# A change to a kernel

A Trainium2 kernel in raw Bass. Each change is traced through the code before it is run; then its result is given, and at the end why.

## The inputs

From the reference program:

~~~python
D_MODEL = 1024
BATCH = 1
SEQ = 512
DEPTH = 2
N_MIXERS = 2
N_Q_HEADS = 16
N_KV_HEADS = 2
HEAD_DIM = 64
QKV_DIM = (N_Q_HEADS + 2 * N_KV_HEADS) * HEAD_DIM
WINDOW = 128
ATTN_BLOCK = 128
N_REL_BUCKETS = 32
REL_MAX_DISTANCE = 128
CONV_DIM = D_MODEL
CONV_WIDTH = 3
N_GROUPS = 4
EXPERTS_PER_GROUP = 8
N_EXPERTS = N_GROUPS * EXPERTS_PER_GROUP
TOP_K_IN_GROUP = 2
EXPERT_FF = 512
MOE_BLOCK = 128
RMS_EPS = 1e-5
N_ATTN_LAYERS = (DEPTH + 1) // 2
N_CONV_LAYERS = DEPTH // 2
kernel_name = "hybrid_swa_shortconv_hmoe"
_drawn_inputs = setup_inputs
def setup_inputs(seed: int = 0) -> dict:
    key = jax.random.key(seed)
    ks = jax.random.split(key, 24)
    f32 = jnp.float32
    nrm = lambda k, shape, s: (jax.random.normal(k, shape, f32) * s)
    D = D_MODEL
    return {
        "x": nrm(ks[0], (BATCH, SEQ, D), 1.0),
        "norm_mix": 1.0 + nrm(ks[1], (DEPTH, D), 0.02),
        "norm_ffn": 1.0 + nrm(ks[2], (DEPTH, D), 0.02),
        "final_norm": 1.0 + nrm(ks[3], (D,), 0.02),
        "rel_bias": nrm(ks[4], (N_REL_BUCKETS, N_Q_HEADS), 0.5),
        "attn_w_qkv": nrm(ks[5], (N_ATTN_LAYERS, D, QKV_DIM), D ** -0.5),
        "attn_b_qkv": nrm(ks[6], (N_ATTN_LAYERS, QKV_DIM), 0.02),
        "attn_w_o": nrm(ks[7], (N_ATTN_LAYERS, N_Q_HEADS * HEAD_DIM, D), (N_Q_HEADS * HEAD_DIM) ** -0.5),
        "attn_b_o": nrm(ks[8], (N_ATTN_LAYERS, D), 0.02),
        "attn_sinks": nrm(ks[9], (N_ATTN_LAYERS, N_Q_HEADS), 1.0),
        "conv_w_in": nrm(ks[10], (N_CONV_LAYERS, D, 3 * CONV_DIM), D ** -0.5),
        "conv_w": nrm(ks[11], (N_CONV_LAYERS, CONV_WIDTH, CONV_DIM), CONV_WIDTH ** -0.5),
        "conv_w_out": nrm(ks[12], (N_CONV_LAYERS, CONV_DIM, D), CONV_DIM ** -0.5),
        "moe_w_group": nrm(ks[13], (DEPTH, D, N_GROUPS), D ** -0.5),
        "moe_b_group": nrm(ks[14], (DEPTH, N_GROUPS), 0.01),
        "moe_w_expert": nrm(ks[15], (DEPTH, D, N_EXPERTS), D ** -0.5),
        "moe_b_expert": nrm(ks[16], (DEPTH, N_EXPERTS), 0.01),
        "moe_w_gate_up": nrm(ks[17], (DEPTH, N_EXPERTS, D, 2 * EXPERT_FF), D ** -0.5),
        "moe_w_down": nrm(ks[18], (DEPTH, N_EXPERTS, EXPERT_FF, D), EXPERT_FF ** -0.5),
    }
def setup_inputs(seed=0):
    import zlib
    import numpy as np
    out = dict(_drawn_inputs(seed))
    spreads = {}
    factors = {}
    for name, (base, spread) in spreads.items():
        noise = np.random.default_rng([zlib.crc32(name.encode()), seed]).standard_normal(out[name].shape)
        drawn = base * np.exp(spread * noise) if base else spread * noise
        out[name] = __import__('jax').numpy.asarray(drawn.astype(out[name].dtype))
    for name, factor in factors.items():
        out[name] = (out[name] * factor).astype(out[name].dtype)
    return out
~~~

## The kernel

This version passes the check below. Parts that the changes do not touch are left out, as marked.

~~~python
from contextlib import ExitStack
import concourse.bass as bass
from concourse import mybir
P = 128
F32R = mybir.dt.float32r
F32 = mybir.dt.float32
I32 = mybir.dt.int32
U32 = mybir.dt.uint32
ALU = mybir.AluOpType
ACT = mybir.ActivationFunctionType
X = mybir.AxisListType.X
BLOCK = 64
# ... lines 13 to 30 left out
def build_trunk(nc, x, norm_mix, norm_ffn, final_norm, rel_bias, w_qkv, b_qkv, w_o, b_o, sinks,
                w_in, conv_w, w_out, w_group, b_group, w_expert, b_expert, w_gate_up, w_down, out):
    _, T, D = x.shape
    TT, DT = T // P, D // P
    L, E = w_gate_up.shape[0], w_gate_up.shape[1]
    FF = w_down.shape[2]
    FT = FF // P
    NG = w_group.shape[2]
    EG = E // NG
    H = sinks.shape[1]
    HD = 64
    KV = (w_qkv.shape[2] - H * HD) // (2 * HD)
    HG = H // KV
    GP = 8
    NR = GP + E
    ROUNDS = T // BLOCK
    HALF = D // 2
# ... lines 48 to 52 left out
    with ExitStack() as ctx:
        def sb(name, shape, dt=F32):
            return ctx.enter_context(nc.sbuf_tensor(name, shape, dt))
        def sem(name):
            return ctx.enter_context(nc.semaphore(name))
# ... lines 58 to 63 left out
        with ExitStack() as first:
            plain = {k: first.enter_context(nc.sbuf_tensor(k, shape, F32)) for k, shape in shared.items()}
        rounded = {k: sb(k + "_parts", shape, F32R) for k, shape in shared.items()}
        big, small, xr, xt, arena = (plain[k] for k in shared)
        h = sb("h", [P, TT, D])
        gain = sb("gain", [P, D])
        ident = sb("ident", [P, P])
# ... lines 71 to 86 left out
        ps = [ctx.enter_context(nc.psum_tensor(f"ps{i}", [P, 512], F32)) for i in range(8)]
# ... lines 88 to 106 left out
        scores = cut(2, HG, 2 * P)
# ... lines 108 to 118 left out
        rden = cut(3, HG)
# ... lines 120 to 129 left out
        def parts(a):
            return bass.AP(tensor=rounded[a.tensor.name], offset=a.offset, ap=[list(x) for x in a.ap])
        xt_low = xr[:].rearrange("p t (d c) -> p d t c", c=P)
        spare = small[:].rearrange("p s a b -> p (s a b)")
# ... lines 134 to 149 left out
        x_high = cut(TT, D)
# ... lines 151 to 176 left out
        query_in = sem("query_in")
# ... lines 178 to 184 left out
        h_biased = sem("h_biased")
        values_ready = sem("values_ready")
        h_ready = sem("h_ready")
        squares = sem("squares")
# ... lines 189 to 194 stand in the diff
        keys_ready = sem("keys_ready")
        xt_even = sem("xt_even")
# ... lines 197 to 200 left out
        qk_ps = sem("qk_ps")
        qk_ready = sem("qk_ready")
        score_ps = sem("score_ps")
        score_ready = sem("score_ready")
# ... lines 205 to 207 left out
        pT_ps = sem("pT_ps")
        pT_ready = sem("pT_ready")
        o_ps = sem("o_ps")
        rden_ready = sem("rden_ready")
        scaled_dve = sem("scaled_dve")
        scaled_act = sem("scaled_act")
        wo_high = sem("wo_high")
        wo_split = sem("wo_split")
        values_ps = sem("values_ps")
        oT_high = sem("oT_high")
        oT_ready = sem("oT_ready")
        mix_ps = sem("mix_ps")
        mix_used = sem("mix_used")
        gates_ps = sem("gates_ps")
        c_ready = sem("c_ready")
        conv_ready = sem("conv_ready")
        logits_ps = sem("logits_ps")
# ... lines 225 to 229 left out
        x_high_ready = sem("x_high_ready")
# ... lines 231 to 233 left out
        class Stage:
            def __init__(self, tag):
# ... lines 236 to 239 left out
                self.gu_done = sem(f"gu_done_{tag}")
# ... lines 241 to 244 left out
                self.down_done = sem(f"down_done_{tag}")
                self.row_ready = [sem(f"row_ready{j}_{tag}") for j in range(2)]
                self.scattered = [sem(f"scattered{j}_{tag}") for j in range(2)]
        main = [Stage(f"m{l}") for l in range(L)]
# ... lines 249 to 251 left out
        QUARTERS = 4
        QC = D // QUARTERS
# ... lines 254 to 279 stand in the diff
            w = big[:, q % BIG_SLOTS].rearrange("p a b -> p (a b)")[:, 0:DT * 3 * QC].rearrange(
                "p (a n) -> p a n", n=QC)[:, :, j * P - q * QC:(j + 1) * P - q * QC]
            return w, spare[:, j % 2 * CONV_W:(j % 2 + 1) * CONV_W].rearrange("p (a n) -> p a n", n=P)
        def out_weights(k):
            at = 2 * CONV_W + k * D if k < 2 else (k - 2) * D
            return big[:, QUARTERS % BIG_SLOTS, k, :], spare[:, at:at + D]
        def out_weights_wait(eng, k):
            if k >= 2:
                eng.wait_ge(gates_ps, DT - 1 if k < 5 else DT)
        block = ctx.enter_context(nc.Block())
        @block.sync
        def _(sp):
            def load_experts_over(l):
                sp.wait_ge(route_ready, l + 1)
                most = sp.value_load(fullest[0:1, 0:1], min_val=0, max_val=T)
                with sp.If(most > BLOCK):
                    with sp.Fori(1, ROUNDS) as r:
                        with sp.If(most > r * BLOCK):
# ... lines 298 to 305 left out
                            sp.wait_ge(over[l].down_done, r * E)
# ... lines 307 to 310 left out
                    sp.nop()
                with sp.Else():
# ... lines 313 to 320 stand in the diff
                        if n < RING:
                            sp.wait_ge(*early_free[n])
                        else:
                            before, used = divmod(n - RING, PIECES)
                            if used < 4:
                                sp.wait_ge(main[l].gu_done, 4 * before + used + 1)
                            else:
                                sp.wait_ge(main[l].down_done, 2 * before + used - 4 + 1)
# ... lines 329 to 332 left out
                        sp.dma_start(ring[l][n % RING], w).then_inc(ring_in[n % RING], 16)
# ... lines 334 to 357 left out
            sp.dma_start(br[:, 0:NG], b_group[0:1, :].to_broadcast([P, NG])).then_inc(router_in[0], 16)
            sp.dma_start(br[:, GP:NR], b_expert[0:1, :].to_broadcast([P, E])).then_inc(router_in[0], 16)
            load_experts(0)
            load_experts_over(0)
            for q in range(QUARTERS):
                if q == 1:
                    load_rows(0)
                dst = big[:, q % BIG_SLOTS].rearrange("p a b -> p (a b)")[:, 0:DT * 3 * QC].rearrange(
                    "p (k g n) -> p k g n", k=DT, g=3)
                if q < BIG_SLOTS:
                    sp.wait_ge(*[(main[0].down_done, E - 2), (main[0].gu_done, 2 * E - 1)][q])
                else:
                    sp.wait_ge(gates_ps, (q - BIG_SLOTS + 1) * QC // P)
                for g in range(3):
                    sp.dma_start(dst[:, :, g, :], w_in[0, :, g * D + q * QC:g * D + (q + 1) * QC]
                                 .rearrange("(k p) n -> p k n", p=P)).then_inc(conv_in[q % 2], 16)
            sp.wait_ge(gates_ps, (QUARTERS - BIG_SLOTS + 1) * QC // P)
            sp.dma_start(big[:, QUARTERS % BIG_SLOTS], w_out[0].rearrange("(k p) n -> p k n", p=P)).then_inc(w_out_in, 16)
# ... lines 376 to 378 left out
            for t in range(TT):
                sp.wait_ge(xr_ready, 4 * TT + t + 1)
                sp.dma_start(out[0, t * P:(t + 1) * P, :], xr[:, t, :]).then_inc(out_done, 16)
            sp.wait_ge(out_done, 16 * TT)
        @block.gpsimd
        def _(pool):
            nc.gpsimd.memset(eps[:], RMS_EPS).then_inc(eps_ready, 1)
            nc.gpsimd.memset(ident[:], 0.0).then_inc(pool_step, 1)
# ... lines 387 to 398 left out
            w, high = key_value_weights()
            pool.wait_ge(kv_in, 16)
            for v in range(2):
                cols = slice(v * KV * HD, (v + 1) * KV * HD)
                nc.gpsimd.tensor_copy(parts(high[:, :, cols]), w[:, :, cols]).then_inc(kv_high, 1)
# ... lines 404 to 417 stand in the diff
            def scatter(S, l, j, i):
                pool.wait_ge(S.row_ready[j], i + 1)
# ... lines 420 to 422 left out
                    in_=y_rows[:, j, :], in_offset=None,
                    bounds_check=2 * NONE - 1, oob_is_err=False).then_inc(S.scattered[j], 16)
# ... lines 425 to 430 stand in the diff
                        .then_inc(x_split, 1)
                with pool.Fori(0, PAIRS) as i:
# ... lines 433 to 454 left out
        def _(act):
            def load_gain(i):
                src = [norm_mix[0:1, :], norm_ffn[0:1, :], norm_mix[1:2, :], norm_ffn[1:2, :],
                       final_norm.rearrange("(a d) -> a d", a=1)][i]
                act.dma_start(gain[:], src.to_broadcast([P, D])).then_inc(gain_in, 16)
            def load_router(l):
                act.dma_start(wr[:, :, 0:NG], w_group[l].rearrange("(p k) n -> p k n", p=P)).then_inc(router_in[l], 16)
                act.dma_start(wr[:, :, GP:NR], w_expert[l].rearrange("(p k) n -> p k n", p=P)).then_inc(router_in[l], 16)
                act.dma_start(br[:, 0:NG], b_group[l:l + 1, :].to_broadcast([P, NG])).then_inc(router_in[l], 16)
                act.dma_start(br[:, GP:NR], b_expert[l:l + 1, :].to_broadcast([P, E])).then_inc(router_in[l], 16)
            def root(i, t):
# ... lines 466 to 472 stand in the diff
                                     accum_out=ss[:, t:t + 1]).then_inc(squares, 1)
                act.wait_ge(squares, TT * i + t + 1)
                if i > 0:
                    act.wait_ge(xr_ready, TT * (i - 1) + t + 1)
                nc.scalar.activation(rstd[:, t:t + 1], ss[:, t:t + 1], ACT.Sqrt,
                                     bias=eps[:], scale=1.0 / D).then_inc(root_ready, 1)
            def take_turned(i, t):
                if i in (0, 2):
                    if i == 2 and t == 0:
                        act.wait_ge(h_ready, 2)
                    for half in range(2):
                        act.wait_ge(xt_ps, 8 * i + 2 * t + half + 1)
                        nc.scalar.activation(parts(xt[:, 4 * half:4 * half + 4, t * P:(t + 1) * P]),
                                             ps[(2 * t + half) % 4][:].rearrange("p (a b) -> p a b", b=P), ACT.Copy)\
                            .then_inc(xt_high, 1)
                    return
# ... lines 489 to 495 stand in the diff
                        take_turned(i, t - 1)
                    root(i, t)
                    if t >= 1 and i in (0, 2):
                        take_turned(i, t - 1)
                if i < 4:
                    take_turned(i, TT - 1)
                    act.wait_ge(xr_ready, TT * (i + 1))
                if i in (0, 2):
                    load_gain(i + 1)
# ... lines 505 to 508 left out
            def split_high(w, high):
# ... lines 510 to 516 stand in the diff
            act.wait_ge(qk_ready, 1)
            nc.scalar.activation(keys[HD:P, 0, :], keys[0:HD, 0, :], ACT.Copy)
            nc.scalar.activation(keys[0:HD, 1, :], keys[HD:P, 1, :], ACT.Copy).then_inc(keys_ready, 1)
# ... lines 520 to 550 stand in the diff
                    att_exp(u + 1)
# ... lines 552 to 559 stand in the diff
                act.wait_ge(shift_ready, 2 * l + 2)
                nc.scalar.activation(rt[:, :, 20:21], rt[:, :, 20:21], ACT.Exp).then_inc(exp_ready, 1)
            def take_picked(S, i):
                act.wait_ge(S.gathered, i * 3 + 1)
                for half in range(2):
                    nc.scalar.activation(picked[:, half * HALF:(half + 1) * HALF], ps[half][:], ACT.Copy)\
# ... lines 566 to 588 left out
            def experts(l):
# ... lines 590 to 597 left out
                with act.If(most > BLOCK):
# ... lines 599 to 607 left out
                        act.nop()
# ... lines 609 to 615 stand in the diff
            def split_conv(j):
# ... lines 617 to 619 left out
                if j >= 2:
                    act.wait_ge(gates_ps, j - 1)
# ... lines 622 to 652 left out
        def _(pe):
            def turn_tile(i, t):
                pe.wait_ge(xr_ready, TT * i + t + 1)
                for half in range(2):
                    f = 2 * t + half
                    if f >= 4:
                        pe.wait_ge(xt_odd if half else xt_even, TT * i + (f - 4) // 2 + 1)
                    for a in range(4):
                        d = half * 4 + a
                        mm = nc.tensor.transpose(ps[f % 4][:, a * P:(a + 1) * P],
                                                 xr[:, t, d * P:(d + 1) * P], ident[:])
                    mm.then_inc(xt_ps, 1)
                if t == TT - 1:
                    pe.wait_ge(xt_even, TT * (i + 1))
                    pe.wait_ge(xt_odd, TT * (i + 1))
# ... lines 668 to 670 left out
            def split_product(bank, left, left_low, right, right_low, start, stop):
                for a, b in ((left, right), (left, right_low), (left_low, right)):
                    mm = nc.tensor.matmul(bank, parts(a), parts(b), start=start and a is left and b is right,
                                          stop=stop and a is left_low)
                return mm
# ... lines 676 to 682 left out
            w, high = key_value_weights()
            for v in range(2):
                pe.wait_ge(kv_split, v + 1)
                cols = slice(v * KV * HD, (v + 1) * KV * HD)
                for k in range(DT):
# ... lines 688 to 708 stand in the diff
                        pe.wait_ge(score_ready, 8 * (u - 1) + hh + 4)
                    j, half = (g * HG + hh) // 2, hh % 2
                    slot = half * 4 + hh // 2
                    bank, col = slot // 2, (slot % 2) * 2 * P
                    r0 = half * HD
                    mm = nc.tensor.matmul(ps[bank][:, col:col + hi * P],
                                          queries(n)[r0:r0 + HD, j, :],
                                          keys[r0:r0 + HD, g, (TT - 1 - n) * P:(TT - 1 - n + hi) * P],
# ... lines 717 to 740 stand in the diff
                last = 0 if n == 0 else 1
                for c in range(last + 1):
                    for half in range(2):
                        mm = nc.tensor.matmul(ps[6][half * HD:(half + 1) * HD, :],
                                              values[:, TT - 1 - n + c, g * HD:(g + 1) * HD],
# ... lines 746 to 760 stand in the diff
                    pe.wait_ge(router_in[l], 16 * (4 + (3 if l else 0)))
                pe.wait_ge(xt_even, TT * (2 * l + 1) + t + 1)
                pe.wait_ge(xt_odd, TT * (2 * l + 1) + t + 1)
                for d in range(DT):
                    mm = nc.tensor.matmul(ps[4][:, t * NR:(t + 1) * NR], xt[:, d, t * P:(t + 1) * P], wr[:, d, :],
                                          start=(d == 0), stop=(d == DT - 1))
                mm.then_inc(logits_ps, 1)
            def keep_busy(n):
                for _ in range(n):
                    nc.tensor.matmul(ps[5][:], ident[:], ident[:].unsqueeze(1).to_broadcast([P, 4, P]),
                                     start=True, stop=True)
            def project(first, i, product):
                for t in range(TT):
                    for ks in ([range(5), range(5, DT)] if t == 0 else [range(DT)]):
                        for half in range(2):
                            f = 2 * t + half
                            if f >= 2:
                                pe.wait_ge(mix_used, first + f - 1)
                            for k in ks:
                                mm = product(ps[6 + f % 2][:], t, half, k)
                            if k == DT - 1:
                                mm.then_inc(mix_ps, 1)
                            if t >= 1 and half == 0:
                                turn_tile(i, t - 1)
                    if t >= 1:
                        logits(i // 2, t - 1)
                keep_busy(3)
# ... lines 788 to 802 stand in the diff
                nc.tensor.matmul(ranks[:, 0:TT], upper[:], marks, start=True, stop=False)
                for t in range(TT - 1):
                    mm = nc.tensor.matmul(ranks[:, t + 1:TT], ones[:],
                                          marks[:, t:t + 1, :].to_broadcast([P, TT - 1 - t, E]),
                                          start=False, stop=(t == TT - 2))
                mm.then_inc(rank_ps, 1)
            def count(l):
                for t in range(TT):
                    mm = nc.tensor.matmul(ps[7][:, 0:E], ones[:], marks[:, t, :], start=(t == 0), stop=(t == TT - 1))
                mm.then_inc(rank_ps, 1)
            def pick(S, i):
                pe.wait_ge(S.selected, i + 1)
                for t in range(TT):
                    for x in (x_high, xr):
                        for half in range(2):
                            mm = nc.tensor.matmul(ps[half][:], parts(sel[:, t].rearrange("p j s -> p (j s)")),
# ... lines 819 to 821 left out
            def turn_picked(S, i):
# ... lines 823 to 825 left out
                for d in range(DT):
                    if d % 4 == 0:
                        pe.wait_ge(S.rows_taken, i * 4 + d // 4 + 1)
                    mm = nc.tensor.transpose(ps[d // 4][:, (d % 4) * P:(d % 4 + 1) * P],
# ... lines 830 to 917 left out
            for j in range(DT):
                w, high = conv_weights(j)
                pe.wait_ge(w_split, CONV_SPLIT + j + 1)
                if j >= 2:
                    pe.wait_ge(conv_ready, j - 1)
                for g in range(3):
                    for k in range(DT):
                        mm = split_product(ps[3 * (j % 2) + g][:], high[:, 3 * k + g, :], w[:, 3 * k + g, :],
                                           xt[:, k, :], xt_low[:, k], k == 0, k == DT - 1)
                mm.then_inc(gates_ps, 1)
            def conv_product(bank, t, half, k):
                if t == 0 and half == 0:
                    pe.wait_ge(w_split, CONV_SPLIT + DT + k + 1)
                w, high = out_weights(k)
                cols = slice(half * HALF, (half + 1) * HALF)
                rows = slice(t * P, (t + 1) * P)
# ... lines 934 to 940 stand in the diff
        def _(dve):
            steps = [0]
            V = nc.vector
            def step(ins):
                ins.then_inc(dve_step, 1)
                steps[0] += 1
                dve.wait_ge(dve_step, steps[0])
            def norm_tile(i, t):
                dve.wait_ge(root_ready, TT * i + t + 1)
                step(V.reciprocal(rstd[:, t:t + 1], rstd[:, t:t + 1]))
                if t == 0:
                    dve.wait_ge(gain_in, 16 * (i + 1))
                out, hs, gs = xr[:, t, :], h[:, t, :], gain[:]
                if i in (1, 3):
                    out = out.rearrange("q (k p) -> q p k", p=P)
                    hs, gs = (a.rearrange("q (p k) -> q p k", p=P) for a in (hs, gs))
                V.scalar_tensor_tensor(out=out, in0=hs, scalar=rstd[:, t:t + 1],
                                       in1=gs, op0=ALU.mult, op1=ALU.mult).then_inc(xr_ready, 1)
            def take_turned(i, t):
                if i in (0, 2):
                    for half in range(2):
                        dve.wait_ge(xt_high, TT * i + 2 * t + half + 1)
                        ds = slice(4 * half, 4 * half + 4)
                        V.tensor_tensor(parts(xt_low[:, ds, t]), ps[(2 * t + half) % 4][:].rearrange(
                            "p (a b) -> p a b", b=P), parts(xt[:, ds, t * P:(t + 1) * P]), ALU.subtract)\
                            .then_inc(xt_odd if half else xt_even, 1)
                    return
                dve.wait_ge(xt_ps, 8 * i + 2 * t + 2)
                V.tensor_copy(xt[:, 4:8, t * P:(t + 1) * P],
                              ps[(2 * t + 1) % 4][:].rearrange("p (a b) -> p a b", b=P)).then_inc(xt_odd, 1)
            def norm(i, produce, ahead=False):
                if ahead:
                    produce(0)
                for t in range(TT):
                    if not ahead:
                        produce(t)
                    elif t + 1 < TT:
                        produce(t + 1)
                    norm_tile(i, t)
                    if t >= 1 and i in (0, 2):
                        take_turned(i, t - 1)
                if i < 4:
                    take_turned(i, TT - 1)
# ... lines 984 to 986 left out
            for b, lo, hi in bucket_bounds():
                x0, x1 = P - 1 + lo, P + hi
                ins = V.tensor_copy(toe[0:H, x0:x1], ps[6][0:H, b:b + 1].to_broadcast([H, x1 - x0]))
            ins.then_inc(toe_ready, 1)
# ... lines 991 to 993 left out
            def split_low(n, w, high):
                dve.wait_ge(w_high, n + 1)
                V.tensor_tensor(parts(w), w, parts(high), ALU.subtract).then_inc(w_split, 1)
            split_low(0, *query_weights(0))
            split_low(1, *query_weights(1))
            dve.wait_ge(qk_ps, 1)
            for g in range(KV):
                half = slice(g * HD, (g + 1) * HD)
                ins = V.tensor_scalar(backwards(keys[half, g, :]), ps[4][half, :], bk[half, :], None, ALU.add)
# ... lines 1003 to 1021 stand in the diff
                for hh in range(HG):
# ... lines 1023 to 1029 stand in the diff
                step(V.tensor_tensor(peak[:, b, :], peak[:, b, :], sink[:, g, :], ALU.max))
                step(V.tensor_scalar(peak[:, b, :], peak[:, b, :], -1.0, None, ALU.mult))
# ... lines 1032 to 1038 stand in the diff
                    dve.wait_ge(probs_ready, HG * u + half * 4 + 4)
                    step(V.tensor_tensor(rden[:, b, heads], sums[:, b, heads], sink_e[:, b, heads], ALU.add))
# ... lines 1041 to 1074 stand in the diff
                    dve.wait_ge(rows_in[t], 16 * (l + 1))
                    step(V.scalar_tensor_tensor(out=h[:, t, :], in0=stage[t][:, 0, :], scalar=gate1[:, t:t + 1],
                                                in1=h[:, t, :], op0=ALU.mult, op1=ALU.add))
                    V.scalar_tensor_tensor(out=h[:, t, :], in0=stage[t][:, 1, :], scalar=gate2[:, t:t + 1],
                                           in1=h[:, t, :], op0=ALU.mult, op1=ALU.add).then_inc(h_ready, 1)
                    dve.wait_ge(h_ready, TT * l + t + 1)
                return add
            def router(l):
# ... lines 1083 to 1099 left out
                for t in range(TT):
                    ins = V.max(gm[:, t, :], gp[:, t, :])
# ... lines 1102 to 1175 left out
            def experts(l):
# ... lines 1177 to 1193 left out
                with dve.If(most > BLOCK):
# ... lines 1195 to 1212 left out
                            dve.nop()
                        dve.nop()
# ... lines 1215 to 1221 stand in the diff
            norm(2, add_rows(0), ahead=True)
            split_low(CONV_SPLIT + 1, *conv_weights(1))
            for b in range(2):
                ins = V.memset(z[:, b, 0:2], 0.0)
            step(ins)
            dve.wait_ge(router_in[1], 16 * 7)
            for j in range(DT):
                b = j % 2
                dve.wait_ge(gates_ps, j + 1)
# ... lines 1231 to 1267 left out
~~~

## The check

Each version is built for the chip and then run in the instruction-level simulator with its race detector on. The run must end, and the outputs must be finite and agree with the reference within bounds. A version can fail by a data race, a semaphore race, a deadlock, NaN or inf, wrong values, a read of memory that it has not written, or a refusal by the build. The simulator fills memory that was never written with NaN and refuses most reads of bytes that still belong to an earlier tile.

## Change 1, to the kernel above

~~~diff
--- before.py
+++ after.py
@@ -189,6 +189,8 @@
         xt_high = sem("xt_high")
         w_high = sem("w_high")
         w_split = sem("w_split")
+        q_high = sem("q_high")
+        q_split = sem("q_split")
         root_ready = sem("root_ready")
         xr_ready = sem("xr_ready")
         xt_ps = sem("xt_ps")
@@ -254,26 +256,32 @@
         halves = [[big[:, s, 0:FT], big[:, s, FT:DT]] for s in range(BIG_SLOTS)]
         late_slot = late.rearrange("p a b c -> p (a b) c")
         xt_slot = xt[:].rearrange("p (a b) c -> p a (b c)", a=FT)
-        ring = [[*halves[0], late_slot, *halves[1], small[:, 0], small[:, 1], xt_slot],
+        ring = [[halves[1][0], small[:, 0], halves[0][1], halves[0][0], late_slot, halves[1][1], small[:, 1], xt_slot],
                 [*halves[1], *halves[0], small[:, 0], small[:, 1], late_slot, xt_slot]]
         def ring_loaded(eng, l, m, q, c):
             at = q * PIECES + c
             eng.wait_ge(ring_in[at % RING], m * (GROUP * PIECES // RING * 16)
                         + (at // RING + 1 + l * PAIRS * PIECES // RING) * 16)
-        CONV_SPLIT = DT
+        CONV_SPLIT = FT
         KV_W = DT * 2 * KV * HD
         def query_weights(j):
-            return big[:, 0, :, j * P:(j + 1) * P], \
-                spare[:, KV_W + j % 2 * D:KV_W + (j % 2 + 1) * D].rearrange("p (k n) -> p k n", n=P)
+            at = 2 * KV_W + (j % 2 + (2 if j in (4, 5) else 0)) * D
+            return big[:, 0, :, j * P:(j + 1) * P], spare[:, at:at + D].rearrange("p (k n) -> p k n", n=P)
         def queries(n):
             return big[:, 0, n, :].rearrange("p (j c) -> p j c", c=P)
         def key_value_weights():
-            return [spare[:, a:a + KV_W].rearrange("p (k n) -> p k n", k=DT) for a in (0, 2 * KV_W)]
+            return [spare[:, a:a + KV_W].rearrange("p (k n) -> p k n", k=DT) for a in (0, KV_W)]
         def mix_weights(k):
-            return big[:, 1, k, :], spare[:, k * D:(k + 1) * D]
-        unit_scores = [scores[:, 0], scores[:, 1], big[:, 0, TT:TT + 2, :].rearrange("p a (b c) -> p (a b) c", c=2 * P)]
-        def turned_bank(u, f):
-            return ps[(4, 5, 7)[(4 * u + f) % 3]]
+            at = (k if k < FT else (6, 7, 4, 5)[k - FT]) * D
+            return big[:, 1, k, :], spare[:, at:at + D]
+        U = TT * KV
+        def unit(u):
+            g, n = divmod(u, TT)
+            return n, g
+        unit_scores = [scores[:, b].rearrange("p (a b) c -> p a b c", b=2) for b in range(2)] + \
+            [big[:, 0, FT:DT, 0:HALF].rearrange("p a (b c) -> p a b c", c=2 * P)]
+        def turned_bank(f):
+            return ps[4 + f % 2]
         CONV_W = DT * 3 * P
         def conv_weights(j):
             q = j * P // QC
@@ -313,8 +321,9 @@
                     sp.nop()
                 sp.nop()
             def load_experts(l):
-                early_free = [(pT_ps, 4 * TT * KV)] * 3 + [(mix_ps, 2 * TT)] * 4 + [(logits_ps, TT)] if l == 0 else \
-                    [(gates_ps, DT)] * 2 + [(mix_ps, 4 * TT)] * 5 + [(logits_ps, 2 * TT)]
+                early_free = [(mix_ps, 2 * TT)] * 2 + [(pT_ps, 4 * 6), (score_ps, 2 * U), (score_ready, HG * U)] + \
+                    [(mix_ps, 4 * TT)] * 2 + [(logits_ps, TT)] if l == 0 else \
+                    [(gates_ps, DT)] * 2 + [(mix_ps, 6 * TT)] * 5 + [(logits_ps, 2 * TT)]
                 for i in range(PAIRS):
                     for c in range(PIECES):
                         n = i * PIECES + c
@@ -404,14 +413,27 @@
                 pool.wait_ge(kv_high, v + 1)
                 nc.gpsimd.tensor_tensor(parts(w[:, :, cols]), w[:, :, cols], parts(high[:, :, cols]), ALU.subtract)\
                     .then_inc(kv_split, 1)
+            def split_query(j):
+                w, high = query_weights(j)
+                if j >= 6:
+                    pool.wait_ge(qk_ps, j - 4 + 3)
+                nc.gpsimd.tensor_copy(parts(high), w).then_inc(q_high, 1)
+                pool.wait_ge(q_high, j - 3)
+                nc.gpsimd.tensor_tensor(parts(w), w, parts(high), ALU.subtract).then_inc(q_split, 1)
+            pool.wait_ge(query_in, 16)
+            split_query(4)
+            split_query(5)
             pool.wait_ge(bo_in, 16)
             for t in range(TT):
                 pool.wait_ge(xr_ready, t + 1)
                 nc.gpsimd.tensor_tensor(h[:, t, :], h[:, t, :], bo, ALU.add).then_inc(h_biased, 1)
+            split_query(6)
+            split_query(7)
             pool.wait_ge(w_o_in, 16)
-            pool.wait_ge(qk_ps, DT + 2)
             for k in range(DT):
                 w, high = mix_weights(k)
+                if k >= FT:
+                    pool.wait_ge(qk_ps, DT if k < 6 else DT + 2)
                 nc.gpsimd.tensor_copy(parts(high), w).then_inc(wo_high, 1)
                 pool.wait_ge(wo_high, k + 1)
                 nc.gpsimd.tensor_tensor(parts(w), w, parts(high), ALU.subtract).then_inc(wo_split, 1)
@@ -425,6 +447,10 @@
             for l in range(L):
                 S = main[l]
                 for t in range(TT):
+                    if l == 0 and t == 0:
+                        pool.wait_ge(o_ps, U)
+                    pool.wait_ge(xr_ready, TT * (2 * l + 1) + t + 1)
+                    nc.gpsimd.tensor_copy(parts(x_high[:, t]), xr[:, t, :]).then_inc(x_high_ready, 1)
                     pool.wait_ge(x_high_ready, TT * l + t + 1)
                     pool.wait_ge(xt_ps, 8 * (2 * l + 1) + 2 * t + 2)
                     nc.gpsimd.tensor_tensor(parts(xr[:, t, :]), xr[:, t, :], parts(x_high[:, t]), ALU.subtract)\
@@ -466,7 +492,7 @@
                 if i == 0:
                     act.wait_ge(x_in[t], 16)
                 elif i % 2 == 1:
-                    act.wait_ge(mix_used, TT * (i - 1) + 2 * t + 2)
+                    act.wait_ge(mix_used, TT * (i + 1) + 2 * t + 2)
                 else:
                     act.wait_ge(h_ready, TT * (i // 2 - 1) + t + 1)
                 nc.scalar.activation(x_high[:, t] if i % 2 else squares_at, h[:, t, :], ACT.Square,
@@ -489,7 +515,6 @@
                 act.wait_ge(xt_ps, 8 * i + 2 * t + 1)
                 nc.scalar.activation(xt[:, 0:4, t * P:(t + 1) * P],
                                      ps[2 * t % 4][:].rearrange("p (a b) -> p a b", b=P), ACT.Copy).then_inc(xt_even, 1)
-                nc.scalar.activation(parts(x_high[:, t]), xr[:, t, :], ACT.Copy).then_inc(x_high_ready, 1)
             def norm(i):
                 for t in range(TT):
                     if t >= 1 and i in (1, 3):
@@ -510,7 +535,7 @@
                 nc.scalar.activation(parts(high), w, ACT.Copy).then_inc(w_high, 1)
             norm(0)
             act.wait_ge(query_in, 16)
-            for j in range(DT):
+            for j in range(FT):
                 if j >= 2:
                     act.wait_ge(qk_ps, j + 1)
                 split_high(*query_weights(j))
@@ -520,31 +545,32 @@
             def att_exp(u):
                 b = u % 3
                 act.wait_ge(peak_ready, u + 1)
-                hi = P if u < KV else 2 * P
+                hi = P if unit(u)[0] == 0 else 2 * P
                 nc.scalar.activation(sink_e[:, b, :], sink_e[:, b, :], ACT.Exp).then_inc(sink_ready, 1)
                 for k in range(HG):
-                    nc.scalar.activation(unit_scores[b][:, k, 0:hi], unit_scores[b][:, k, 0:hi], ACT.Exp,
+                    s = unit_scores[b][:, k // 2, k % 2, 0:hi]
+                    nc.scalar.activation(s, s, ACT.Exp,
                                          bias=peak[:, b, k:k + 1], accum_out=sums[:, b, k:k + 1])\
                         .then_inc(probs_ready, 1)
             def att_scale(u):
                 b = u % 3
-                hi = P if u < KV else 2 * P
+                hi = P if unit(u)[0] == 0 else 2 * P
                 act.wait_ge(rden_ready, 2 * u + 2)
                 for k in range(HG // 2, HG):
-                    nc.scalar.activation(unit_scores[b][:, k, 0:hi], unit_scores[b][:, k, 0:hi], ACT.Copy,
+                    s = unit_scores[b][:, k // 2, k % 2, 0:hi]
+                    nc.scalar.activation(s, s, ACT.Copy,
                                          scale=rden[:, b, k:k + 1]).then_inc(scaled_act, 1)
             def att_turn(u):
                 for f in range(4):
                     act.wait_ge(pT_ps, 4 * u + f + 1)
                     nc.scalar.activation(probsT[:, 2 * f:2 * f + 2],
-                                         turned_bank(u, f)[:].rearrange("p (a c q) -> p a c q", a=2, c=2),
+                                         turned_bank(f)[:].rearrange("p (a c q) -> p a c q", a=2, c=2),
                                          ACT.Copy).then_inc(pT_ready, 1)
             def att_take_out(u):
-                n, g = u // KV, u % KV
+                n, g = unit(u)
                 act.wait_ge(o_ps, u + 1)
                 nc.scalar.activation(parts(xt[:, 4 * g:4 * g + 4, n * P:(n + 1) * P]),
                                      ps[6][:].rearrange("p (a b) -> p a b", b=P), ACT.Copy).then_inc(oT_high, 1)
-            U = TT * KV
             att_exp(0)
             for u in range(U):
                 if u + 1 < U:
@@ -552,8 +578,14 @@
                 att_scale(u)
                 if u >= 1:
                     att_take_out(u - 1)
+                if u == U - 1:
+                    root(1, 0)
                 att_turn(u)
             att_take_out(U - 1)
+            for t in range(1, TT):
+                root(1, t)
+                take_turned(1, t - 1)
+            take_turned(1, TT - 1)
             def router(l):
                 act.wait_ge(shift_ready, 2 * l + 1)
                 nc.scalar.activation(rt[:, :, 16:20], rt[:, :, 16:20], ACT.Exp).then_inc(exp_ready, 1)
@@ -609,7 +641,6 @@
                     act.nop()
                 with act.Else():
                     act.nop()
-            norm(1)
             router(0)
             experts(0)
             load_gain(2)
@@ -688,21 +719,22 @@
                     mm = split_product(ps[4 + v][:], high[:, k, cols], w[:, k, cols], xt[:, k, :], xt_low[:, k],
                                        k == 0, k == DT - 1)
                 mm.then_inc(qk_ps, 1)
-            for j in range(DT):
+            def queries_of(j, bank):
                 w, high = query_weights(j)
+                for k in range(DT):
+                    mm = split_product(bank, high[:, k, :], w[:, k, :], xt[:, k, :], xt_low[:, k],
+                                       k == 0, k == DT - 1)
+                mm.then_inc(qk_ps, 1)
+            for j in range(FT):
                 pe.wait_ge(w_split, j + 1)
                 pe.wait_ge(qk_ready, j + 1)
-                for k in range(DT):
-                    mm = split_product(ps[4 + j % 2][:], high[:, k, :], w[:, k, :], xt[:, k, :], xt_low[:, k],
-                                       k == 0, k == DT - 1)
-                mm.then_inc(qk_ps, 1)
+                queries_of(j, ps[4 + j % 2][:])
                 if j == 1:
                     for t in range(TT):
                         mm = nc.tensor.transpose(ps[7][:, t * P:(t + 1) * P], valuesT[:, t * P:(t + 1) * P], ident[:])
                     mm.then_inc(values_ps, 1)
-            U = TT * KV
             def att_scores(u):
-                n, g = u // KV, u % KV
+                n, g = unit(u)
                 hi = 1 if n == 0 else 2
                 for hh in range(HG):
                     if u >= 1 and hh % 4 == 0:
@@ -717,24 +749,24 @@
                                           start=True, stop=True, skip_group_check=True)
                     if hh % 4 == 3:
                         mm.then_inc(score_ps, 1)
-            def att_turn(u):
-                n = u // KV
-                for f in range(4):
+            def att_turn(u, fs):
+                n, _ = unit(u)
+                for f in fs:
                     if f < 2:
                         pe.wait_ge(scaled_dve, u + 1)
                     else:
                         pe.wait_ge(scaled_act, 4 * u + 2 * f - 2)
-                    if 4 * u + f >= 3:
-                        pe.wait_ge(pT_ready, 4 * u + f - 2)
+                    if 4 * u + f >= 2:
+                        pe.wait_ge(pT_ready, 4 * u + f - 1)
                     for a in range(2):
                         for c in range(2):
                             if n == 0 and c == 1:
                                 continue
-                            mm = nc.tensor.transpose(turned_bank(u, f)[:, (2 * a + c) * P:(2 * a + c + 1) * P],
-                                                     unit_scores[u % 3][:, 2 * f + a, c * P:(c + 1) * P], ident[:])
+                            mm = nc.tensor.transpose(turned_bank(f)[:, (2 * a + c) * P:(2 * a + c + 1) * P],
+                                                     unit_scores[u % 3][:, f, a, c * P:(c + 1) * P], ident[:])
                     mm.then_inc(pT_ps, 1)
             def att_out(u):
-                n, g = u // KV, u % KV
+                n, g = unit(u)
                 if u >= 1:
                     pe.wait_ge(oT_ready, u)
                 pe.wait_ge(pT_ready, 4 * u + 4)
@@ -746,15 +778,48 @@
                                               probsT[:, half * 4:half * 4 + 4, c, :],
                                               start=(c == 0), stop=(c == last))
                 mm.then_inc(o_ps, 1)
-            pe.wait_ge(qk_ready, DT + 2)
+            def late_queries(j):
+                pe.wait_ge(q_split, j - FT + 1)
+                if j > FT:
+                    pe.wait_ge(qk_ready, j + 2)
+                queries_of(j, ps[7][:])
+            def project_heads(g, t, half, bank):
+                f = 2 * TT * g + 2 * t + half
+                if f >= 1:
+                    pe.wait_ge(mix_used, f)
+                pe.wait_ge(oT_ready, TT * g + t + 1)
+                cols = slice(half * HALF, (half + 1) * HALF)
+                for a in range(FT):
+                    k = g * FT + a
+                    w, high = mix_weights(k)
+                    if t == 0 and half == 0:
+                        pe.wait_ge(wo_split, k + 1)
+                    mm = split_product(bank, xt[:, k, t * P:(t + 1) * P], xt_low[:, k, t], high[:, cols], w[:, cols],
+                                       a == 0, a == FT - 1)
+                mm.then_inc(mix_ps, 1)
+            pe.wait_ge(qk_ready, FT + 2)
             pe.wait_ge(keys_ready, 1)
             pe.wait_ge(values_ready, 1)
             att_scores(0)
             att_scores(1)
-            for u in range(U):
+            late_queries(4)
+            att_scores(2)
+            late_queries(5)
+            att_turn(0, (0, 1))
+            late_queries(6)
+            att_turn(0, (2, 3))
+            late_queries(7)
+            att_out(0)
+            for u in range(1, U):
                 if u + 2 < U:
+                    if unit(u + 2) == (0, 1):
+                        pe.wait_ge(qk_ready, DT + 2)
                     att_scores(u + 2)
-                att_turn(u)
+                att_turn(u, (0, 1))
+                g, t = divmod(u - 1, TT)
+                project_heads(g, t, 0, ps[7][:])
+                att_turn(u, (2, 3))
+                project_heads(g, t, 1, ps[7][:])
                 att_out(u)
             def logits(l, t):
                 if t == 0:
@@ -788,15 +853,18 @@
                 turn_tile(i, TT - 1)
                 logits(i // 2, TT - 1)
                 keep_busy(5)
-            def attention_product(bank, t, half, k):
-                if t == 0 and half == 0:
-                    pe.wait_ge(wo_split, k + 1)
-                w, high = mix_weights(k)
-                cols = slice(half * HALF, (half + 1) * HALF)
-                return split_product(bank, xt[:, k, t * P:(t + 1) * P], xt_low[:, k, t], high[:, cols], w[:, cols],
-                                     k == 0, k == DT - 1)
-            pe.wait_ge(oT_ready, U)
-            project(0, 1, attention_product)
+            turn_tile(1, 0)
+            project_heads(1, TT - 1, 0, ps[7][:])
+            turn_tile(1, 1)
+            project_heads(1, TT - 1, 1, ps[7][:])
+            logits(0, 0)
+            logits(0, 1)
+            turn_tile(1, 2)
+            logits(0, 2)
+            keep_busy(2)
+            turn_tile(1, 3)
+            logits(0, 3)
+            keep_busy(4)
             def router(l):
                 pe.wait_ge(mask_ready, l + 1)
                 ranks = ps[5][:, 0:TT * E].rearrange("p (t e) -> p t e", e=E)
@@ -934,7 +1002,7 @@
                 return split_product(bank, gated[:, k, rows], gated_low[:, k, rows], high[:, cols], w[:, cols],
                                      k == 0, k == DT - 1)
             pe.wait_ge(conv_ready, DT)
-            project(2 * TT, 3, conv_product)
+            project(4 * TT, 3, conv_product)
             router(1)
             experts(1)
         @block.vector
@@ -1003,19 +1071,20 @@
             ins.then_inc(qk_ready, 1)
             dve.wait_ge(qk_ps, 2)
             V.tensor_scalar(backwards(valuesT), ps[5][:], bv, None, ALU.add).then_inc(qk_ready, 1)
-            for j in range(DT):
+            def take_queries(j, bank):
                 dve.wait_ge(qk_ps, j + 3)
-                V.tensor_scalar(big[:, 0, 0:TT, j * P:(j + 1) * P], ps[4 + j % 2][:].rearrange("p (n c) -> p n c", c=P),
+                V.tensor_scalar(big[:, 0, 0:TT, j * P:(j + 1) * P], bank[:].rearrange("p (n c) -> p n c", c=P),
                                 bq[:, j:j + 1], HD ** -0.5, ALU.add, ALU.mult).then_inc(qk_ready, 1)
-                if j + 2 < DT:
+            for j in range(FT):
+                take_queries(j, ps[4 + j % 2])
+                if j + 2 < FT:
                     split_low(j + 2, *query_weights(j + 2))
                 if j == 2:
                     dve.wait_ge(values_ps, 1)
                     V.tensor_copy(values, ps[7][:].rearrange("p (t n) -> p t n", t=TT)).then_inc(values_ready, 1)
             dve.wait_ge(bias_in, 16 * 4)
-            U = TT * KV
             def att_bias(u):
-                n, g, b = u // KV, u % KV, u % 3
+                (n, g), b = unit(u), u % 3
                 hi = P if n == 0 else 2 * P
                 if u >= 3:
                     dve.wait_ge(pT_ps, 4 * (u - 2))
@@ -1023,7 +1092,7 @@
                     if hh % 4 == 0:
                         dve.wait_ge(score_ps, 2 * u + hh // 4 + 1)
                     k = (hh % 2) * 4 + hh // 2
-                    ins = V.tensor_tensor_reduce(unit_scores[b][:, k, 0:hi], ps[k // 2][:, (k % 2) * 2 * P:(k % 2) * 2 * P + hi],
+                    ins = V.tensor_tensor_reduce(unit_scores[b][:, k // 2, k % 2, 0:hi], ps[k // 2][:, (k % 2) * 2 * P:(k % 2) * 2 * P + hi],
                                                  bias[:, g, k, 0:hi], 1.0, PAD, ALU.add, ALU.max, peak[:, b, k:k + 1])
                     ins.then_inc(score_ready, 1)
                 dve.wait_ge(score_ready, HG * (u + 1))
@@ -1032,7 +1101,7 @@
                 V.tensor_tensor(sink_e[:, b, :], sink[:, g, :], peak[:, b, :], ALU.add).then_inc(peak_ready, 1)
             def att_scale(u):
                 b = u % 3
-                hi = P if u < KV else 2 * P
+                hi = P if unit(u)[0] == 0 else 2 * P
                 dve.wait_ge(sink_ready, u + 1)
                 for half in range(2):
                     heads = slice(half * 4, half * 4 + 4)
@@ -1041,34 +1110,60 @@
                     V.reciprocal(rden[:, b, heads], rden[:, b, heads]).then_inc(rden_ready, 1)
                     if half == 0:
                         dve.wait_ge(rden_ready, 2 * u + 1)
-                        V.tensor_tensor(unit_scores[b][:, heads, 0:hi], unit_scores[b][:, heads, 0:hi],
-                                        rden[:, b, heads].unsqueeze(2).to_broadcast([P, 4, hi]),
-                                        ALU.mult).then_inc(scaled_dve, 1)
+                        s = unit_scores[b][:, 0:2, :, 0:hi]
+                        V.tensor_tensor(s, s, rden[:, b, heads].rearrange("p (a b) -> p a b", b=2).unsqueeze(3)
+                                        .to_broadcast([P, 2, 2, hi]), ALU.mult).then_inc(scaled_dve, 1)
             def att_take_out(u):
-                n, g = u // KV, u % KV
+                n, g = unit(u)
                 dve.wait_ge(oT_high, u + 1)
                 V.tensor_tensor(parts(xt_low[:, 4 * g:4 * g + 4, n]), ps[6][:].rearrange("p (a b) -> p a b", b=P),
                                 parts(xt[:, 4 * g:4 * g + 4, n * P:(n + 1) * P]), ALU.subtract).then_inc(oT_ready, 1)
+            def add_heads(g, t, half):
+                f = 2 * TT * g + 2 * t + half
+                dve.wait_ge(mix_ps, f + 1)
+                hs = h[:, t, half * HALF:(half + 1) * HALF]
+                V.tensor_tensor(hs, ps[7][:], hs, ALU.add).then_inc(mix_used, 1)
             att_bias(0)
             att_bias(1)
-            for u in range(U):
-                att_scale(u)
+            take_queries(4, ps[7])
+            att_scale(0)
+            att_bias(2)
+            take_queries(5, ps[7])
+            take_queries(6, ps[7])
+            att_scale(1)
+            take_queries(7, ps[7])
+            dve.wait_ge(h_biased, TT)
+            for u in range(1, U):
+                g, t = divmod(u - 1, TT)
                 if u + 2 < U:
                     att_bias(u + 2)
-                if u >= 1:
-                    att_take_out(u - 1)
+                att_take_out(u - 1)
+                add_heads(g, t, 0)
+                if u + 1 < U:
+                    att_scale(u + 1)
+                else:
+                    norm_tile(1, 0)
+                add_heads(g, t, 1)
             att_take_out(U - 1)
-            dve.wait_ge(h_biased, TT)
+            norm_tile(1, 1)
+            take_turned(1, 0)
+            add_heads(1, TT - 1, 0)
+            norm_tile(1, 2)
+            take_turned(1, 1)
+            add_heads(1, TT - 1, 1)
+            take_turned(1, 2)
+            norm_tile(1, 3)
+            take_turned(1, 3)
             def add_mix(l):
                 def add(t):
                     for half in range(2):
                         f = 2 * t + half
                         if half == 1 and t >= 1:
                             take_turned(2 * l + 1, t - 1)
-                        dve.wait_ge(mix_ps, 2 * TT * l + f + 1)
+                        dve.wait_ge(mix_ps, 2 * TT * (l + 1) + f + 1)
                         hs = h[:, t, half * HALF:(half + 1) * HALF]
                         V.tensor_tensor(hs, ps[6 + f % 2][:], hs, ALU.add).then_inc(mix_used, 1)
-                    dve.wait_ge(mix_used, 2 * TT * l + 2 * t + 2)
+                    dve.wait_ge(mix_used, 2 * TT * (l + 1) + 2 * t + 2)
                 return add
             def add_rows(l):
                 def add(t):
@@ -1215,7 +1310,6 @@
                     dve.nop()
                 with dve.Else():
                     dve.nop()
-            norm(1, add_mix(0))
             router(0)
             experts(0)
             split_low(CONV_SPLIT, *conv_weights(0))
~~~

### Trace

1. The hunks, in order.
- Semaphores `q_high` and `q_split` are added.
- `ring[0]` is reordered, `CONV_SPLIT` becomes 4, and the `spare` offsets for query, key/value and mix weights move. `unit` becomes group-major, `unit_scores` gets pairs, and `turned_bank` uses ps[4] and ps[5].
- `early_free` gets new conditions.
- Pool gains `split_query(4..7)`, new waits on `qk_ps`, and the `x_high` copy.
- ACT gets a new `mix_used` count in `root`, loses the `x_high` copy, splits four query blocks, and inlines norm(1).
- PE gets late queries in ps[7], `project_heads`, and an inlined tail. Conv projection counts from `4 * TT`.
- DVE gets `take_queries`, `add_heads`, a new interleave, an inlined norm(1), and new `add_mix` counts.

2. Space in `spare`. `KV_W` = 8·256 = 2048. Key/value low is at 0–2047 and high at 2048–4095. Query highs: j = 0..3 alternate at 4096 and 5120, j = 4, 5 sit at 6144 and 7168, and j = 6, 7 reuse 4096 and 5120. `pool.wait_ge(qk_ps, j - 4 + 3)` gives 5 for j = 6, which is two key/value products plus j = 0, 1, 2, so the slot's old reader is done; j = 7 gives 6. Mix highs k = 0..3 cover 0–4095, and Pool already passed `qk_ps` 5. k = 4, 5 take 6144 and 7168 after `qk_ps` 8 (j = 4, 5 done), and k = 6, 7 take 4096 and 5120 after 10. Closed.

3. Does `unit_scores[2]` = big[:, 0, 4:8, 0:512] destroy live query weights? Columns 0–511 belong to j = 0..3, and PE waits `qk_ready` 6 before any score. j = 4..7 use columns 512 and up, and `take_queries` writes rows 0–3 only. Group 0 heads need j = 0..3; unit 4 = (0, 1) waits `qk_ready` 10. Closed.

4. Startup order for deadlock. PE: scores 0, 1, query 4, scores 2, query 5, turns 0/1 of unit 0, query 6, turns 2/3, query 7, out 0. DVE: bias 0, 1, take 4, scale 0, bias 2, takes 5 and 6, scale 1, take 7. `late_queries(5)` waits `qk_ready` 7, given by take 4; query 6 waits 8, query 7 waits 9. Turns of unit 0 need `scaled_dve` 1 and `scaled_act` 2 and 4, all from scale 0 and ACT's unit 0. Pool's `split_query(6)` needs norm 0 and `qk_ps` 5, both earlier. No cycle.

5. Is ps[7] free at the first `project_heads`, where f = 0 has no `mix_used` wait? It waits `oT_ready` 1, issued on DVE after take 7; DVE is strict FIFO (the Trainium skill's TensorE page). Also, ACT overwrites xt tile 0 only after `o_ps` 1, and out 0 follows query 7 on PE. Closed.

6. Middle trip u = 4. PE waits `score_ready` 8·5+4 = 44 for scores 6, set by bias 5 in DVE's trip 3. `turned_bank(0)` waits `pT_ready` 15, and ACT's turns of unit 3 give 16. `project_heads(0, 3, 0)` has f = 6: `mix_used` 6, `oT_ready` 4. DVE's bias 6 waits `pT_ps` 16, already reached. Scale 5 supplies trip 5. Closed.

7. Last trip u = 7. `root(1, 0)` waits `mix_used` 8+0+2 = 10, reached at f = 9 in trip 5. `norm_tile(1, 0)` writes xr[:, 0], which aliases `xt_low[:, k, 0]`; both projections of tile 0 ended by then. For t = 1, 2, 3 the counts 12, 14, 16 precede the writes likewise. `root` writes x_high[:, 0] before `att_turn(7)`; the arena offsets are left out, so an overlap there is undecided.

8. Tail. turn_tile(1, 0) needs `xr_ready` 5; project f = 14, 15 wait `mix_used` 14, 15. `turn_tile(1, 2)` reuses banks 0 and 1 after `xt_even` and `xt_odd` 5. Logits in ps[4] follow `pT_ready` 32, which `att_out(7)` waited. Conv's `mix_ps` runs 17..24, and `first` = 16 matches. `w_split` holds 4 query counts, matching `CONV_SPLIT` = 4. Closed.

9. The `x_high` copy on Pool: SBUF to SBUF, with xr read after `xr_ready`, and the in-place subtract after its own `x_high_ready` and `xt_ps`. Counts TT·l+t+1 stay. The operands are legal for Pool.

10. Early frees for layer 0. Slot 0, big[:, 1, 0:4], and slot 1, small[:, 0], hold mix weights of group 0: `mix_ps` 8 is right. Slot 2, big[:, 0, 4:8], holds units 2 and 5: `pT_ps` 24 is right. Slot 3 holds the queries: `score_ps` 16 covers all eight units. Slots 5 and 6: `mix_ps` 16. Slot 7: logits. Slot 4, `late`, matches the bias by size (2·8·256 = 4096), and `score_ready` 64 follows its last read, though its definition is left out.

11. What else depends on the ring order? The conv loads into big[:, 0] and big[:, 1] wait `[(main[0].down_done, E - 2), (main[0].gu_done, 2 * E - 1)][q]`, and those lines are unchanged. The wait formulas (`used < 4` on `gu_done`, the rest on `down_done`, 4 and 2 counts a pair) give six pieces a pair, 96 pieces for 32 experts, ring 8. The last fill is n = 88..95: slots 0 and 1 hold pair 14's down pieces, slots 2–5 pair 15's gate/up pieces 0–3, slots 6 and 7 its down pieces.

12. Old order: big[:, 0] was slots 0 and 1, so `down_done` 2·14+2 = 30 = E − 2 was exact. big[:, 1] was slots 3 and 4, gate/up pieces 1 and 2, so `gu_done` 63 = 2E − 1 was exact. New order: big[:, 0] is slots 3 and 2, holding pair 15's gate/up pieces 1 and 0, whose release is `gu_done` 62. The wait is still `down_done` 30. big[:, 1] is slots 0 and 5; slot 5 holds piece 3, released at 64, while the wait is 63.

13. Does the conv load touch those bytes? It covers DT·3·QC = 6144 of 8192 elements, that is rows 0–5: all of big[:, 0, 0:4] (slot 3) and half of slot 2. Yes.

14. Does anything else order it? Before q = 0, SP runs `load_experts_over(0)`; with no expert over 64 rows it takes the `Else`, and about 32 rows an expert are expected. `load_rows(0)` stands only before q = 1, so it may shield big[:, 1] but not q = 0. If PE ran pair 15's gate/up before pair 14's down, `down_done` 30 would imply `gu_done` 64; PE's expert loop is left out. The load order (gate/up of a pair, then its downs) and the two exact old waits, listed down 30 then gu 63, fit a pair finishing before the next starts. Then at 30 the weights of expert 30 lie unread, or still arriving, in big[:, 0] while the conv DMA writes there. Queue order does not help: the Trainium skill's DMA page says DMAs on one queue are not ordered by it.

15. Weighing. The attention rewrite closes at every printed count. The stale conv wait is the fault: a DMA write into ring slots 2 and 3 against PE reads (and the ring's own DMA writes) that `down_done` 30 does not order in the likely pair order. The detector would meet it as a data race before values are compared. The remaining doubt is the unseen PE expert order, which could make the wait sufficient. The forecast is a data race on big[:, 0].

Verdict before the run: it fails with a data race (chance of passing: 35 in 100).

### Result

The version failed with a data race.

~~~text
RaceCondition: Single-core race (core 0)
WRITE(big) without proper synchronization with prior op READ(big) which is PE instruction #2042, but this WRITE is only synchronized with PE instructions through #2040. The current op is SDMA packets on HWDGE queue of SP (qSPDynamicHW) engines 0,1,2,3,4,5,6,7,8,9,10,11,12,13,14,15 (#115 on engine 0).
Prior Instruction I-3429 :  PE Matmult out=[dt.float32@ps2_set+32768:[[512, 64], [1, 512]]] in=[dt.float32@big_set+4608:[[16384, 128], [1, 512]], dt.float32@arena_set+5120:[[13328, 128], [1, 64]]] start_tensor_calc=True stop_tensor_calc=False tile_size=(128, 64) tile_position=(0, 64) 
Current Instruction I-340 :  SP DMACopy wait:S[down_done_m0]>=30 out=[dt.float32@big_set:[[16384, 128], [768, 8], [1, 256]]] in=[dt.float32@in_conv_w_in_dram_set:[[3072, 128], [393216, 8], [1, 256]]] queue=qSPDynamicHW mode=Copy oob_is_err=True cce_op=AluOpType.bypass single_packet=False ant_dge_precooked=True  update:S[conv_in0]+=16
~~~

## Trying a fix

Step 12 found it: `down_done_m0` >= 30 is the stale `E - 2`. PE #2042 reads `big` at 4608, row 4, ring slot 2 (piece 0 of pair 15); the SP copy waits only through #2040. Its second entry, 63 against 64, is mended too.

~~~diff
--- before.py
+++ after.py
@@ -375,5 +375,5 @@
                     "p (k g n) -> p k g n", k=DT, g=3)
                 if q < BIG_SLOTS:
-                    sp.wait_ge(*[(main[0].down_done, E - 2), (main[0].gu_done, 2 * E - 1)][q])
+                    sp.wait_ge(main[0].gu_done, 2 * E - 2 + 2 * q)
                 else:
                     sp.wait_ge(gates_ps, (q - BIG_SLOTS + 1) * QC // P)
~~~

Count 62 releases pieces 0 and 1 of pair 15, which fill all of big[:, 0]; count 64 releases piece 3 in big[:, 1, 4:8]. Slot 0 held a down piece of pair 14, which PE read earlier, as #2040 before #2042 shows. All of layer 0's ring loads are issued before these waits, so no new deadlock is expected. The left-out uses of `late` and the unseen second layer could still hide a fault or wrong values. Chance of passing: 84 in 100.

The patched version passed the check.

The pass confirms that waiting for `gu_done` 62 cures the reported race; the reordered ring stays. It adds no more order than the ring's own counts ask. What it gives up is the early load of `big[:, 0]` at `down_done` 30, which was right for the old ring order and is not safe with the new one. The second entry, raised from 63 to 64, agrees with the count for slot 5, but no run tested it alone, and the patched version was not run on a chip.

## Why change 1 failed

A wait that guards a reuse must, by itself or with other order in the program, come after the last use of the last piece held in those bytes; the Trainium skill's overview says that engines synchronize only through semaphores. Before the change `halves[0]` was ring slots 0 and 1, whose last release was exactly the wait's old count. After the change it is slots 3 and 2, whose last release is `gu_done` 62, and the wait for `down_done` 30 comes before that. A chip could be harmed, since conv weights may replace expert weights before the matmul reads them (not run).

The trace in hindsight. The forecast of a data race on `big[:, 0]` was right. Steps 11 to 13 decided it, by comparing the last fill of each slot with the unchanged conv wait. Step 14 inferred that a pair finishes before the next starts, with the PE expert loop left out; the message's order of PE instructions supports this. The second gap in step 12, at slot 5, was not reported: the run stopped at the first race, and `load_rows(0)` might also have covered it. The `arena` overlap in step 7 and the `late` slot in step 10 rest on left-out lines; the patched version's run reported no fault there.

To carry over. When a change permutes which buffers a ring's slots name, recompute for the last trip which piece each buffer holds, and check every later reuse of those buffers whose wait was counted for the old order.
